# Trunk layer with gated linear attention, memory cross-attention, pooling and branch mixing

A Trainium2 kernel in Tile, and a series of changes to it. Each change is traced through the code, then its result is given.

The kernel normalises prompt and sample rows and projects them with `w_in` as a sequence of seven-product block multiplications, where each fp32 operand is split into a high and a low `float32r` part and `mm3` adds three matmuls in PSUM. Between products, `fill` advances generators that emit the cross-attention, gated linear attention and pooling work in small paced steps, and these pass intermediate results through DRAM scratch tensors. A last phase applies `w_branch` and `w_out`, with a sigmoid gate whose input is loaded from scratch, and writes the outputs. Working tiles come from tagged pools: `ring` has 14 slots, `own` 4, `w2` 8, `ws` 2, and the PSUM tag `pz` 2. The tensor and sync engines keep program order, other engines may be reordered, and tracked dependencies supply every semaphore.

## The inputs

The reference program's inputs, by name, type and shape:

~~~text
x_prompt: float32 [1, 1024, 1024]
x_sample: float32 [8, 1, 1024]
mem_prompt: float32 [1, 256, 1024]
cache_mem_k: float32 [1, 8, 256, 4, 256]
cache_mem_v: float32 [1, 8, 256, 4, 256]
state_gla: float32 [1, 8, 4, 128, 256]
state_pool: float32 [1, 8, 15, 1024]
w_in: float32 [1, 1024, 10256]
w_a2: float32 [1, 16, 512]
b_a: float32 [1, 512]
gla_gain: float32 [1, 1024]
pool_w: float32 [1, 4, 256, 256]
pool_scale: float32 [1, 1024]
w_mk: float32 [1, 1024, 1024]
w_mv: float32 [1, 1024, 1024]
w_branch: float32 [1, 3, 1024, 1024]
w_out: float32 [1, 1024, 1024]
norm_gain: float32 [1, 1024]
final_gain: float32 [1024]
~~~

## The kernel

This version passes the check below. Parts that the changes do not touch are left out, as marked.

~~~python
import math
from contextlib import ExitStack
import concourse.bass as bass
import concourse.tile as tile
from concourse import mybir
from concourse.masks import make_identity
from concourse._compat import with_exitstack
F32 = mybir.dt.float32
F32R = mybir.dt.float32r
I32 = mybir.dt.int32
U8 = mybir.dt.uint8
BF16 = mybir.dt.bfloat16
AF = mybir.ActivationFunctionType
ALU = mybir.AluOpType
AX = mybir.AxisListType
P = 128
D = 1024
T = 1024
NS = 8
TT = T + NS
NK = D // P
NH = 4
DK = 128
DV = 256
NM = 256
EPS = 1e-6
TAU = 16.0
CH = ((0, 384), (384, 384), (768, 264))
HT = TT // 2
QT = HT // 2
CT = 256
GATE = 16
NE = 30
NR = 14
WORK_A, WORK_B = 503.0, 100.0
WINDOWS = (2, 4, 8, 16)
HIST = 15
O_Q, O_K, O_V, O_G, O_A, O_U, O_PG, O_XQ, O_XG, O_M = (
    0, 512, 1024, 2048, 3072, 3088, 4112, 5136, 6160, 7184)
EW = 1032
EXP_LN_SET = 6
@with_exitstack
def trunk_kernel(ctx: ExitStack, tc: tile.TileContext,
                 x_p, x_s, mem, ck, cv, st_gla, st_pool, w_in, w_a2, b_a, gla_gain,
                 pool_w, pool_scale, w_mk, w_mv, w_branch, w_out, norm_gain, final_gain,
                 y_p, y_s, o_mk, o_mv, o_gla_p, o_pool_p, o_gla_s, o_pool_s):
    nc = tc.nc
    x_p, x_s, mem = x_p[0], x_s[:, 0, :], mem[0]
    ck, cv, st_gla, st_pool = ck[0], cv[0], st_gla[0], st_pool[0]
    w_in, w_a2, b_a, gla_gain = w_in[0], w_a2[0], b_a[0], gla_gain[0]
    pool_w, pool_scale, w_mk, w_mv = pool_w[0], pool_scale[0], w_mk[0], w_mv[0]
# ... lines 52 to 57 left out
    def exp_ln_table():
        load = nc.scalar.add_instruction(mybir.InstLoadActFuncSet(
            act_func_set_id=EXP_LN_SET, name=nc.get_next_instruction_name(), engine=nc.scalar.engine,
            ins=[], outs=[]))
        for i in table["others"]:
            tc.add_manual_dep(load.ins, i.ins.name, nosync, reason="table set")
        table["load"], table["others"] = load, []
    def act(out, x, func, **kw):
        i = nc.scalar.activation(out, x, func, **kw)
        if func in (AF.Sigmoid, AF.Silu):
            table["others"].append(i)
            for e in table["exps"]:
                tc.add_manual_dep(i.ins, e.ins.name, nosync, reason="table set")
        else:
            tc.add_manual_dep(i.ins, table["load"].ins.name, nosync, reason="table set")
            table["new"].append(i)
        return i
    def other_table():
        table["exps"], table["new"] = table["new"], []
    exp_ln_table()
    cp = ctx.enter_context(tc.tile_pool(name="cp", bufs=1))
    dr = ctx.enter_context(tc.tile_pool(name="dr", bufs=1, space=bass.MemoryType.DRAM))
    ep = ctx.enter_context(tc.tile_pool(name="ep", bufs=NE))
    wk = ctx.enter_context(tc.tile_pool(name="wk", bufs=1))
    ps = ctx.enter_context(tc.tile_pool(name="ps", bufs=1, space=bass.MemoryType.PSUM))
    ctx.enter_context(tc.manual_schedule(engines={nc.tensor.engine, nc.sync.engine}))
    def PX():
        return ps.tile([P, 512], F32, tag="px", name="px", bufs=6)
    def PZ():
        return ps.tile([P, 512], F32, tag="pz", name="pz", bufs=2)
    def shaped(t, shape):
        n = math.prod(shape)
        t = t[:, :n]
        if len(shape) == 2:
            t = t.rearrange("p (a b) -> p a b", a=shape[0])
        elif len(shape) == 3:
            t = t.rearrange("p (a b c) -> p a b c", a=shape[0], b=shape[1])
        return t
    def E(shape, dt=F32, name="e"):
        return shaped(ep.tile([P, EW], dt, tag="e", name=name), shape)
    def R(shape, dt=F32, name="r"):
        return shaped(wk.tile([P, 512], dt, tag="ring", name=name, bufs=NR), shape)
    def V(shape, dt=F32, name="v"):
        return shaped(wk.tile([P, 512], dt, tag="own", name=name, bufs=4), shape)
    def RAW(name):
        return wk.tile([P, 4, CT], F32, tag="raw", name=name, bufs=3)
    def W2(name, dt=F32R):
        return wk.tile([P, 4, P], dt, tag="w2", name=name, bufs=8)
    def Q(name):
        return wk.tile([P, QT], F32, tag="q", name=name, bufs=5)
    def tiny(w, name="t", bufs=8):
        return wk.tile([P, 16], F32, tag="t", name=name, bufs=bufs)[:, :w]
    ident = cp.tile([P, P], F32, name="ident")
    make_identity(nc, ident)
    nmask = cp.tile([P, P], U8, name="nmask")
# ... lines 113 to 117 left out
    zeros = cp.tile([P, P], F32, name="zeros")
    nc.gpsimd.memset(zeros, 0.0)
    smask = cp.tile([P, CT], BF16, name="smask")
    nc.gpsimd.memset(smask, 1.0)
    nc.gpsimd.memset(smask.rearrange("p (c t) -> p c t", t=64)[:, :, 0:1], 0.0)
    epst = cp.tile([P, 4], F32, name="epst")
# ... lines 124 to 126 left out
    vec = cp.tile([P, 32], F32, name="vec")
# ... lines 128 to 131 left out
    def vectors():
        t = PZ()
        nc.tensor.transpose(t[:, :32], rows[:32], ident[:32, :32])
        nc.vector.tensor_copy(vec, t[:, :32])
    ngain, ggain, pscale, bav = vec[:, 0:8], vec[:, 8:16], vec[:, 16:24], vec[:, 24:28]
    rc = cp.tile([P, 4, 16], F32, name="rc")
# ... lines 138 to 144 left out
    sel = cp.tile([P, 4, NS], F32, name="sel")
# ... lines 146 to 151 left out
    pm = cp.tile([P, 2, NS, 32], F32, name="pm")
    nc.vector.memset(pm, 0.0)
    qm = pm[:, 0]
    w2 = cp.tile([P, 512], F32, name="w2")
    nc.vector.memset(w2, 0.0)
    ssq = cp.tile([P, 16], F32, name="ssq")
    nc.vector.memset(ssq, 1.0)
    smp = cp.tile([P, 33 * NS], F32, name="smp")
    brs = [cp.tile([P, NK, NS], F32, name=f"brs{n}") for n in range(3)]
    als = cp.tile([P, NS], F32, name="als")
    S_XQ, S_Q, S_K, S_V, S_U = 0, 8, 12, 16, 24
    def smp_of(j, n=1):
        return smp[:, NS * j:NS * (j + n)].rearrange("p (a b) -> p a b", a=n)
    def scratch(n, name, shape):
        return [dr.tile(list(shape), F32, name=f"{name}{i}") for i in range(n)]
    PAIR = (P, 4, HT)
# ... lines 168 to 177 left out
    def split(dst_hi, dst_lo, src, scale=None):
        if scale is None:
            last["hi"] = nc.scalar.activation(dst_hi, src, AF.Copy)
            last["lo"] = nc.vector.tensor_tensor(dst_lo, src, dst_hi.bitcast(F32), op=ALU.subtract)
        else:
            nc.scalar.activation(dst_hi, src, AF.Copy, scale=scale)
            nc.vector.scalar_tensor_tensor(dst_lo, src, scale, dst_hi.bitcast(F32), op0=ALU.mult, op1=ALU.subtract)
    def split_r(src, shape, name, scale=None):
        hi, lo = R(shape, F32R, name + "h"), R(shape, F32R, name + "l")
        split(hi, lo, src, scale)
        return hi, lo
    def split_in(x, shape, name, scale=None):
        hi, lo = R(shape, F32R, name + "h"), x.bitcast(F32R)
        split(hi, lo, x, scale)
        return hi, lo
    def mm3(out, lh, ll, rh, rl, start, stop, more=False):
        nc.tensor.matmul(out, lhsT=lh, rhs=rh, start=start, stop=False, skip_group_check=more)
        nc.tensor.matmul(out, lhsT=lh, rhs=rl, start=False, stop=False, skip_group_check=more)
        nc.tensor.matmul(out, lhsT=ll, rhs=rh, start=False, stop=stop, skip_group_check=more)
    def rstd_of(ssq, inv_n, parts=P):
        n = ssq.shape[-1]
        v = tiny(n, "rv")[:parts]
        r = tiny(n, "rr")[:parts]
        q = tiny(n, "rq")[:parts]
        nc.vector.tensor_scalar(v, ssq, inv_n, EPS, op0=ALU.mult, op1=ALU.add)
        act(r, v, AF.Ln)
        act(r, r, AF.Exp, scale=-0.5)
        nc.vector.tensor_tensor(q, r, r, op=ALU.mult)
        nc.vector.tensor_tensor(q, q, v, op=ALU.mult)
        nc.vector.tensor_scalar(q, q, -0.5, 1.5, op0=ALU.mult, op1=ALU.add)
        nc.vector.tensor_tensor(r, r, q, op=ALU.mult)
        return r
    xs_t = E([D], name="xs")[:NS]
    nc.sync.dma_start(out=xs_t, in_=x_s)
    x_t, memx = [], []
    def load_x(tb):
        x_t.append(E([D], name=f"x{tb}"))
        nc.sync.dma_start(out=x_t[tb], in_=x_p[tb * P:(tb + 1) * P, :])
    for tb in range(4):
        load_x(tb)
    wa = R([NK, 32], name="wa")
    nc.vector.memset(wa, 0.0)
    def small_loads():
        nc.sync.dma_start(out=wa[:, :, :GATE], in_=w_in[:, O_A:O_A + GATE].rearrange("(k p) n -> p k n", p=P))
        for j in range(4):
            nc.sync.dma_start(out=w2[32 * j:32 * j + GATE], in_=w_a2)
    ORDER = (2, 0, 1)
    class Pair:
        def __init__(self, src, dst, s0=None, gated=None):
            self.src, self.dst, self.s0, self.gated, self.raw = src, dst, s0, gated, [None, None]
        def load(self, i):
            raw = RAW("raw")
            nc.sync.dma_start(out=raw, in_=self.src.rearrange("(k p) n -> p k n", p=P)[:, 4 * i:4 * i + 4])
            self.raw[i] = raw
        def operands(self):
            lo, hi = self.raw
            a11, a12, a21, a22 = lo[:, :, :P], hi[:, :, :P], lo[:, :, P:], hi[:, :, P:]
            def of(x, y, op, s=None):
                s = wk.tile([P, 4, P], F32, tag="ws", name="ws", bufs=2) if s is None else s
                nc.vector.tensor_tensor(s, x, y, op=op)
                return s
            def parts(src, name):
                h, l = W2(name + "h"), W2(name + "l")
                split(h, l, src)
                return h, l
            yield parts(a11, "a11")
            yield parts(a12, "a12")
            s1 = of(a21, a22, ALU.add)
            s2 = of(s1, a11, ALU.subtract)
            yield parts(s2, "s2")
            yield parts(s1, "s1")
            yield parts(of(a11, a21, ALU.subtract), "s3")
            yield parts(of(a12, s2, ALU.subtract, s2), "s4")
            yield parts(a22, "a22")
    def cols_of(off):
        return w_in[:, off:off + 2 * P]
    pairs = []
    for off, dst, s0, n in ((O_XQ, xq_raw, S_XQ, 4), (O_Q, q_scr, S_Q, 2), (O_K, k_scr, S_K, 2),
                            (O_V, v_scr4, S_V, 4), (O_U, u_scr, S_U, 4)):
# ... lines 257 to 261 left out
    NPAIR = len(pairs)
    seq = [(0, 0)]
    for i in range(NPAIR):
        seq += [(i, j) for j in range(1, 5)]
        if i + 1 < NPAIR:
            seq.append((i + 1, 0))
        seq += [(i, 5), (i, 6)]
    RIGHT = ("11", "21", "t2", "t1", "t3", "22", "t4")
    AHEAD = 3
    left, prep = {}, {"n": 0}
    def prepare(n):
        while prep["n"] < min(n + 1, len(seq)):
            i, j = seq[prep["n"]]
            p = pairs[i]
            if j == 0:
                p.gen = p.operands()
            left[i, j] = next(p.gen)
            if (i, j) == (0, 1):
                pairs[1].load(0)
            if j == 4 and i + 1 < NPAIR:
                pairs[i + 1].load(1)
            elif j == 6 and i + 2 < NPAIR:
                pairs[i + 2].load(0)
            prep["n"] += 1
# ... lines 286 to 290 left out
    for a in range(2):
        memx.append(E([D], name=f"memx{a}"))
        nc.sync.dma_start(out=memx[a], in_=mem[a * P:(a + 1) * P, :])
    memT = []
    def mem_transposed():
        for k2 in range(NK // 2):
            t = PZ()
            for j in range(2):
                for a in range(2):
                    k = 2 * k2 + j
                    nc.tensor.transpose(t[:, j * NM + a * P: j * NM + (a + 1) * P], memx[a][:, k * P:(k + 1) * P], ident)
            memT.append(R([2, NM], name="memT"))
            nc.vector.tensor_copy(memT[k2].rearrange("p j m -> p (j m)"), t)
    def mem_weights(n):
        h, o = divmod(n, 2)
        raw = [R([2, DV], name="wm") for _ in range(4)]
        for i in range(4):
            nc.sync.dma_start(out=raw[i], in_=(w_mk, w_mv)[o][i * 256:(i + 1) * 256, h * DV:(h + 1) * DV]
                              .rearrange("(k p) n -> p k n", p=P))
        return raw
# ... lines 311 to 327 left out
    def norm_rows(ts, cols):
        for j, x in enumerate(ts):
            m = x.shape[0]
            jk = E([D], name="junk")
            nc.scalar.activation(jk[:m], x, AF.Square, accum_out=ssq[:m, cols + j:cols + j + 1])
        r = rstd_of(ssq[:, cols:cols + len(ts)], 1.0 / D)
        for j, x in enumerate(ts):
            m = x.shape[0]
            if j % 2:
                nc.scalar.activation(x, x, AF.Copy, scale=r[:m, j:j + 1])
            else:
                nc.vector.tensor_scalar(x, x, r[:m, j:j + 1], None, op0=ALU.mult)
# ... lines 340 to 352 left out
    def sample_columns(ts, i, h):
        tv = ts.rearrange("p (k b) -> p k b", b=NS)
        for k2 in range(4):
            nc.vector.tensor_tensor(h[k2][:, :, 512:HT], tv[:, 2 * k2:2 * k2 + 2, 4 * i:4 * i + 4],
                                    ngain[:, 2 * k2:2 * k2 + 2, None].to_broadcast([P, 2, 4]), op=ALU.mult)
# ... lines 358 to 371 left out
    def operand(name, k, src):
        hi, lo = (E([2, HT], F32R, name=f"o{name}{k}{j}") for j in range(2))
        split(hi, lo, src)
        ops.setdefault(name, []).append((hi, lo))
    def product(acc, n, start):
        i, j = seq[n]
        lh, ll = left[i, j]
        for c in range(2):
            for k in range(4):
                hi, lo = ops[RIGHT[j]][k // 2]
                rh, rl = (x[:, k % 2, c * QT:(c + 1) * QT] for x in (hi, lo))
                mm3(acc[c][:, :QT], lh[:, k, :], ll[:, k, :], rh, rl, start and k == 0, k == 3, not start)
            yield c
# ... lines 385 to 387 left out
        def saved(acc, c, name):
            r = Q(name)
            nc.scalar.activation(r, acc[c][:, :QT], AF.Copy)
            return r
        def piece(t, h, c):
            return t[:, h, c * QT:(c + 1) * QT]
        def diagonal(x, e):
            if e == 0:
                return x[:, 0:16].rearrange("p (a b) -> p a b", b=4)[:, 0:4:3]
            return x[:, 4:12].rearrange("p (a b) -> p a b", b=4)
# ... lines 398 to 410 left out
        def gate(t, h):
            if p.gated:
                act(t[:, h], t[:, h], AF.Silu)
        def mixed(e):
            if p.gated:
                n, g = p.gated
                for i in range(2):
                    ch, hf = divmod((0, 3, 1, 2)[2 * e + i], 2)
                    p.mix[e].append(loaded(mix_scr[n][g][:, ch, 512 * hf:512 * hf + 512], [512], "mix"))
# ... lines 420 to 469 left out
    def chunk_of(scr, c):
        return scr[:, c // 2:4:2, (c % 2) * CT:(c % 2 + 1) * CT]
    def mix_chunk(n, h, c):
        return mix_scr[n][h][:, :, c * CT:(c + 1) * CT]
    def loaded(src, shape, name, alloc=None):
        t = (alloc or R)(shape, name=name)
        nc.sync.dma_start(out=t, in_=src)
        return t
    def column0(t, d):
        return t.rearrange("p (i d j r) -> p i d j r", i=2, d=2, j=4)[:, :, d, :, 0]
    def perm8(ap):
        return ap.rearrange("p (i j) -> p i j", i=2)
    cross = {}
    def cross_load(h):
        cross["raw", h] = [loaded(mkv_scr[o][h], [2, DV], "mkv") for o in range(2)]
    def cross_memory(h):
        mk, mv = cross["raw", h]
        t = PZ()
        for i in range(2):
            for a in range(2):
                nc.tensor.transpose(t[:, i * NM + a * P:i * NM + (a + 1) * P], mk[:, a, i * P:(i + 1) * P], ident)
        cross["mk", h] = split_r(t.rearrange("p (i m) -> p i m", i=2), [2, NM], "mkT")
        cross["mv", h] = split_in(mv, [2, DV], "mvs")
    def cross_fetch(h, c):
        cross["xq", h, c] = loaded(chunk_of(xq_raw[h], c), [2, CT], "xq")
    def cross_queries(h, c):
        cross["q", h, c] = split_in(cross["xq", h, c], [2, CT], "xqs", 1.0 / 16.0)
    def cross_scores(h, c):
        xh, xl = cross["q", h, c]
# ... lines 499 to 504 left out
        nm = tiny(2, "nm")
        nc.vector.tensor_reduce(nm, t.rearrange("p (j m) -> p j m", j=2), axis=AX.X, op=ALU.max, negate=True)
        p = R([2, NM], name="p")
        sm = tiny(2, "sm")
# ... lines 509 to 514 left out
    def cross_weights(h, c):
        p = cross["p", h, c]
        t = PZ()
        for a in range(2):
            for j in range(2):
                nc.tensor.transpose(t[:, (2 * a + j) * P:(2 * a + j + 1) * P], p[:, j, a * P:(a + 1) * P], ident)
        cross["pT", h, c] = split_r(t.rearrange("p (a t) -> p a t", a=2), [2, CT], "pT")
    def cross_values(h, c):
        ph, pl_ = cross["pT", h, c]
        vh, vl = cross["mv", h]
        g = R([2, CT], name="xo")
        t = PZ()
        for i in range(2):
            cs = slice(i * P, (i + 1) * P)
            for a in range(2):
                mm3(t[:, i * CT:(i + 1) * CT], vh[:, a, cs], vl[:, a, cs], ph[:, a], pl_[:, a], a == 0, a == 1)
        nc.scalar.activation(g, t.rearrange("p (i t) -> p i t", i=2), AF.Copy)
        nc.gpsimd.dma_start(out=mix_chunk(2, h, c), in_=g)
    def cross_sample(h):
        xs = tiny(16, "xs").rearrange("p (i b) -> p i b", i=2)
        nc.vector.tensor_scalar(xs, smp_of(S_XQ + 2 * h, 2), 1.0 / 16.0, None, op0=ALU.mult)
        t = PZ()
        for i in range(2):
            nc.tensor.transpose(t[:NS, i * P:(i + 1) * P], xs[:, i], ident)
        qn = R([DV], name="qn")
        nc.scalar.activation(qn[:NS], t[:NS, :DV], AF.Copy)
        nc.gpsimd.dma_start(out=xq_scr[h], in_=qn[:NS])
        yield 1.2
        sc = wk.tile([P, 16], F32, tag="sc", name="sc", bufs=2)
        for b2 in range(4):
            qb = V([2, DV], name="qb")
            nc.gpsimd.dma_start(out=qb, in_=xq_scr[h][2 * b2:2 * b2 + 2].partition_broadcast(P))
            for bb in range(2):
                b = 2 * b2 + bb
                kc = loaded(ck[b, :, h, :].rearrange("(a p) d -> p a d", p=P), [2, DV], "kc", V)
                for a in range(2):
                    nc.vector.tensor_tensor_reduce(kc[:, a, :], kc[:, a, :], qb[:, bb, :],
                                                   scale=1.0, scalar=0.0, op0=ALU.mult, op1=ALU.add,
                                                   accum_out=sc[:, a * NS + b:a * NS + b + 1])
            yield 2.2
        yield 0.5
        yield 0.5
        yield 0.5
        t = PZ()
        for a in range(2):
            nc.tensor.transpose(t[:NS, a * P:(a + 1) * P], sc[:, a * NS:(a + 1) * NS], ident)
        nm = tiny(1, "nm")[:NS]
        nc.vector.tensor_reduce(nm, t[:NS, :NM], axis=AX.X, op=ALU.max, negate=True)
        p = R([NM], name="ps")[:NS]
        sm = tiny(1, "sm")[:NS]
# ... lines 565 to 573 left out
        def own_values(i):
            return [loaded(cv[4 * i + j, :, h, :].rearrange("(a p) d -> p a d", p=P), [2, DV], "vc", V) for j in range(4)]
        vc = own_values(0)
        yield 1.2
        yield 0.5
        cs = R([2, DV], name="cs")
        for i in range(2):
# ... lines 581 to 585 left out
            nc.scalar.activation(cs[:, i], t[:, :DV], AF.Copy)
            vc = own_values(1) if i == 0 else None
            yield 1.2
            yield 0.5
# ... lines 590 to 597 left out
    def cross_steps():
        def scores(n):
            cross_scores(n // 4, n % 4)
        def memory(n):
            if n % 4 == 0:
                cross_memory(n // 4)
        def weights(n):
            cross_weights(n // 4, n % 4)
        def values(n):
            cross_values(n // 4, n % 4)
        samples = chain_of(cross_sample(h) for h in range(NH))
        cross_load(0)
        cross_memory(0)
# ... lines 611 to 614 left out
        for s in range(16 + 2):
            if s < 16:
# ... lines 617 to 620 left out
                if s + 2 < 16:
                    cross_fetch(*divmod(s + 2, 4))
            if s % 4 == 2 and s < 14:
                cross_load(s // 4 + 1)
            if s >= 1:
                yield next(samples, 0)
            if 0 <= s - 2:
                values(s - 2)
                yield 1.7
            if s % 4 == 3 and s < 15:
                memory(s + 1)
                yield 2
            if 0 <= s - 1 < 16:
                weights(s - 1)
                yield 1.7
            for _ in range(3):
                if s >= 1:
                    yield next(samples, 0)
        yield from samples
    def chain_of(gens):
        for g in gens:
            yield from g
    gla = {}
    def gate_exps(t, w, h, z, m):
        nc.scalar.activation(z, t, AF.Abs, bias=bav[:, h:h + 1])
        nc.vector.tensor_scalar(m, t, bav[:, h:h + 1], 0.0, op0=ALU.add, op1=ALU.min)
        act(z, z, AF.Exp, scale=-1.0)
        act(z, z, AF.Ln, bias=one_c)
        nc.vector.tensor_tensor(m, m, z, op=ALU.subtract)
    def gla_load(h, c):
        alc = wk.tile([P, CT], F32, tag="alc", name="alc", bufs=2)
        nc.sync.dma_start(out=alc, in_=al_scr[c // 2][:, (c % 2) * CT:(c % 2 + 1) * CT])
        kq = R([2, CT], name="kq")
        for j, scr in enumerate((k_scr, q_scr)):
            nc.sync.dma_start(out=kq[:, j], in_=scr[h // 2][:, 2 * (h % 2) + c // 2, (c % 2) * CT:(c % 2 + 1) * CT])
        gla["in", h, c] = alc, kq
    def gla_gates(h, c):
        alc, kq = gla["in", h, c]
        t = PZ()
        nc.tensor.matmul(t[:, :CT], lhsT=w2[:, h * P:(h + 1) * P], rhs=alc, start=True, stop=True)
        bz = R([2, CT], name="bz")
        b, z = bz[:, 0], bz[:, 1]
# ... lines 663 to 665 left out
        dec = wk.tile([P, 4], F32, tag="dec", name="dec", bufs=3)
        d2 = dec.rearrange("p (c e) -> p c e", e=2)
        act(d2, bl, AF.Exp, scale=1.0 / TAU)
        decp = wk.tile([P, 2], F32, tag="decp", name="decp", bufs=3)
        nc.vector.tensor_tensor(decp, d2[:, :, 0], d2[:, :, 1], op=ALU.mult)
        blp = wk.tile([P, 4], F32, tag="blp", name="blp", bufs=2)
# ... lines 672 to 689 left out
    def gla_within(h, pr):
        c, cs = pr // 2, slice((pr % 2) * P, (pr % 2 + 1) * P)
        v = gla["v", h, c]
        kq, kiqi, _ = gla["g", h, c]
        kt, qd, ki, qi = (x[:, cs] for x in (kq[:, 0], kq[:, 1], kiqi[:, 0], kiqi[:, 1]))
        t = PZ()
        nc.tensor.matmul(t[0:64, 0:P], lhsT=ki[:, 0:64], rhs=qi, start=True, stop=True)
        nc.tensor.matmul(t[64:P, 0:P], lhsT=ki[:, 64:P], rhs=qd, start=True, stop=True)
        nc.tensor.transpose(t[:, P:2 * P], kt, ident)
        for i in range(2):
            nc.tensor.transpose(t[:, (2 + i) * P:(3 + i) * P], v[:, i, cs], ident)
        nc.vector.copy_predicated(t[:, 0:P], nmask, zeros)
        gla["w", h, pr] = split_r(t, [512], "akv")
    def gla_recur(h, pr):
        c, cs = pr // 2, slice((pr % 2) * P, (pr % 2 + 1) * P)
        hi, lo = gla["w", h, pr]
        _, kiqi, decp = gla["g", h, c]
        st = gla.get(("st", h))
        t = PZ()
        td, to = t[:, :DV], t[:, DV:]
        mm3(td, hi[:, P:2 * P], lo[:, P:2 * P], hi[:, 2 * P:], lo[:, 2 * P:], True, True)
        mm3(to, hi[:, :P], lo[:, :P], hi[:, 2 * P:], lo[:, 2 * P:], True, st is None)
        if st is not None:
            nc.tensor.matmul(to, lhsT=kiqi[:, 1, cs], rhs=st, start=False, stop=True)
        s2 = wk.tile([P, DV], F32, tag="st", name="st", bufs=2)
        if st is None:
            nc.vector.tensor_copy(s2, td)
        else:
            nc.vector.scalar_tensor_tensor(s2, st, decp[:, pr % 2:pr % 2 + 1], td, op0=ALU.mult, op1=ALU.add)
        gla["st", h] = s2
        if pr == 7:
            nc.gpsimd.dma_start(out=o_gla_p[h], in_=s2)
        if pr % 2 == 0:
            sq = wk.tile([P, 2], F32, tag="sq", name="sq", bufs=3)
            gla["o", h, c] = R([2, DV], name="on"), sq
        on, sq = gla["o", h, c]
        nc.scalar.activation(on[:, pr % 2], to, AF.Copy)
        nc.scalar.activation(to, to, AF.Square, accum_out=sq[:, pr % 2:pr % 2 + 1])
        if pr % 2:
            r = rstd_of(sq, 1.0 / DV)
            for j in range(2):
                nc.scalar.activation(on[:, j], on[:, j], AF.Copy, scale=r[:, j:j + 1])
    def gla_values(h, c):
        gla["v", h, c] = loaded(chunk_of(v_scr4[h], c), [2, CT], "v")
    def gla_out(h, c):
        on, _ = gla["o", h, c]
        g = R([2, CT], name="go")
        t = PZ()
        for i in range(2):
            for j in range(2):
                nc.tensor.transpose(t[:, i * CT + j * P:i * CT + (j + 1) * P], on[:, j, i * P:(i + 1) * P], ident)
        for i in range(2):
            nc.scalar.activation(g[:, i], t[:, i * CT:(i + 1) * CT], AF.Copy, scale=ggain[:, 2 * h + i:2 * h + i + 1])
        nc.gpsimd.dma_start(out=mix_chunk(0, h, c), in_=g)
    def gla_sample(h):
        t = PZ()
        for i in range(2):
            nc.tensor.transpose(t[:NS, i * P:(i + 1) * P], smp_of(S_V + 2 * h + i)[:, 0], ident)
        vs = R([DV], name="vs")
        nc.scalar.activation(vs[:NS], t[:NS, :DV], AF.Copy)
        nc.gpsimd.dma_start(out=v_scr[h], in_=vs[:NS])
        yield 1
        t = PZ()
        nc.tensor.matmul(t[:, :NS], lhsT=w2[:, h * P:(h + 1) * P], rhs=als, start=True, stop=True)
        z, m = tiny(NS, "gz"), tiny(NS, "gm")
        gate_exps(t[:, :NS], NS, h, z, m)
        dec = wk.tile([P, NS], F32, tag="as", name="as", bufs=2)
        act(dec, m, AF.Exp, scale=1.0 / TAU)
        nc.vector.tensor_scalar(qm[:, :, 0], smp_of(S_Q + h)[:, 0], DK ** -0.5, None, op0=ALU.mult)
        yield 2
        ks = smp_of(S_K + h)[:, 0]
        def fetch(b0):
            s0 = loaded(st_gla[b0:b0 + 2, h].rearrange("b k v -> k b v"), [2, DV], "s0", V)
            vb = V([2, DV], name="vb")
            nc.gpsimd.dma_start(out=vb, in_=v_scr[h][b0:b0 + 2].partition_broadcast(P))
            return s0, vb
        def states(b0, s0, vb):
            for i in range(2):
                b = b0 + i
                nc.scalar.activation(s0[:, i], s0[:, i], AF.Copy, scale=dec[:, b:b + 1])
                nc.vector.scalar_tensor_tensor(s0[:, i], vb[:, i], ks[:, b:b + 1], s0[:, i], op0=ALU.mult, op1=ALU.add)
            nc.gpsimd.dma_start(out=o_gla_s[b0:b0 + 2, h].rearrange("b k v -> k b v"), in_=s0)
            return s0
        os_ = R([2, DV], name="os")
        sq = wk.tile([P, 2], F32, tag="sqs", name="sqs", bufs=2)
        for i in range(2):
            fetched = [fetch(4 * i + b0) for b0 in (0, 2)]
            yield 1
            yield 0.5
            s0 = []
            for b0 in (0, 2):
                s0.append(states(4 * i + b0, *fetched[b0 // 2]))
                yield 1.5
            yield 0.5
            t = PZ()
            for j in range(4):
                nc.tensor.matmul(t[32 * j:32 * j + 32, :DV], lhsT=qm[:, 4 * i + j, :], rhs=s0[j // 2][:, j % 2, :],
                                 start=True, stop=True)
            nc.scalar.activation(os_[:, i], t[:, :DV], AF.Copy)
            nc.scalar.activation(t[:, :DV], t[:, :DV], AF.Square, accum_out=sq[:, i:i + 1])
            yield 1
        r = rstd_of(sq, 1.0 / DV)
        for i in range(2):
            nc.scalar.activation(os_[:, i], os_[:, i], AF.Copy, scale=r[:, i:i + 1])
        yield 1
        yield 0.5
        t = PZ()
        for i in range(2):
            for d in range(2):
                nc.tensor.transpose(t[:, (2 * i + d) * P:(2 * i + d + 1) * P], os_[:, i, d * P:(d + 1) * P], ident)
        for d in range(2):
            nc.vector.tensor_scalar(perm8(brs[0][:, 2 * h + d]), column0(t, d), ggain[:, 2 * h + d:2 * h + d + 1], None,
                                    op0=ALU.mult)
        yield 1.2
    def gla_steps():
        samples = chain_of(gla_sample(h) for h in range(NH))
        N = 16
        gla_load(0, 0)
        gla_load(0, 1)
        gla_gates(0, 0)
        gla_values(0, 0)
        yield 5
        for n in range(N + 1):
            h, c = divmod(n, 4)
            ph, pc = divmod(n - 1, 4)
            if n + 1 < N:
                gla_gates(*divmod(n + 1, 4))
                yield 5
            if n < N:
                gla_within(h, 2 * c)
                yield 2
            if n > 0:
                gla_recur(ph, 2 * pc + 1)
                yield 2
            if n < N:
                gla_within(h, 2 * c + 1)
                yield 2
                if n + 2 < N:
                    gla_load(*divmod(n + 2, 4))
                if n + 1 < N:
                    gla_values(*divmod(n + 1, 4))
                gla_recur(h, 2 * c)
                yield 2
            if n > 0:
                gla_out(ph, pc)
                yield 2
            if n >= 2:
                for _ in range(2):
                    yield next(samples, 0)
        yield from samples
    HALO = 16
    def pool_steps():
        def group_fetch(g):
            raw = loaded(pool_w[g].rearrange("(k p) n -> p k n", p=P), [2, DV], "pwr", V)
            hist = V([DV], name="hist")
            nc.sync.dma_start(out=hist[:NS * HIST], in_=st_pool.rearrange("b j c -> (b j) c")[:, g * DV:(g + 1) * DV])
            return raw, hist
        fetched = group_fetch(0)
        for g, w in enumerate(WINDOWS):
            raw, hist = fetched
            pw = split_r(raw, [2, DV], "pw")
            fetched = group_fetch(g + 1) if g < 3 else None
            us = smp_of(S_U + 2 * g, 2)
            t = PZ()
            for i in range(2):
                nc.tensor.matmul(t[:, i * NS:(i + 1) * NS], lhsT=hist[:NS * HIST, i * P:(i + 1) * P],
                                 rhs=sel[:NS * HIST, g, :], start=True, stop=True)
            for i in range(2):
                nc.tensor.transpose(t[:NS, (1 + i) * P:(2 + i) * P], us[:, i], ident)
            f = tiny(16, "f8").rearrange("p (i b) -> p i b", i=2)
            ds = wk.tile([P, 2, NS], F32, tag="ds", name="ds", bufs=2)
            nc.vector.tensor_tensor(f, t[:, :2 * NS].rearrange("p (i b) -> p i b", i=2), us, op=ALU.add)
            nc.vector.scalar_tensor_tensor(ds, f, 1.0 / w, us, op0=ALU.mult, op1=ALU.subtract)
            hr = R([DV], name="hr")
            nc.scalar.activation(hr[:NS], t[:NS, P:3 * P], AF.Copy)
            nc.gpsimd.dma_start(out=o_pool_s[:, HIST - 1, g * DV:(g + 1) * DV], in_=hr[:NS])
            yield 3
            diffs, us_ = {}, {}
            def rows(c):
                c0 = (c % 2) * CT
                for i in range(2):
                    u = R([HALO + CT], name="u")
                    row = 2 * i + c // 2
                    if c == 0:
                        nc.gpsimd.memset(u[:, :HALO], 0.0)
                    elif c == 2:
                        nc.sync.dma_start(out=u[:, :HALO], in_=u_scr[g][:, row - 1, 512 - HALO:512])
                    if c % 2:
                        nc.sync.dma_start(out=u, in_=u_scr[g][:, row, c0 - HALO:c0 + CT])
                    else:
                        nc.sync.dma_start(out=u[:, HALO:], in_=u_scr[g][:, row, c0:c0 + CT])
                    us_[c, i] = u
            def windows(c):
                n = HALO + CT
                diff = R([2, CT], name="df")
                for i in range(2):
                    u = us_[c, i]
                    s, step = u, 1
                    while step < w:
                        s2 = R([n], name="sw")
                        lo = 2 * step - 1
                        nc.vector.tensor_tensor(s2[:, lo:n], s[:, lo:n], s[:, lo - step:n - step], op=ALU.add)
                        s, step = s2, 2 * step
                    u0 = 0
                    if c == 0:
                        u0 = 16
                        f = tiny(16, "f")
                        nc.vector.tensor_tensor(f, s[:, HALO:HALO + 16], rc[:, g, :], op=ALU.mult)
                        nc.vector.tensor_tensor(diff[:, i, :16], f, u[:, HALO:HALO + 16], op=ALU.subtract)
                    nc.vector.scalar_tensor_tensor(diff[:, i, u0:], s[:, HALO + u0:], 1.0 / w, u[:, HALO + u0:],
                                                   op0=ALU.mult, op1=ALU.subtract)
                diffs[c] = split_r(diff, [2, CT], "df")
            def mixed(c):
                dh, dl = diffs[c]
                gt = R([2, CT], name="po")
                t = PZ()
                for i in range(2):
                    cs = slice(i * P, (i + 1) * P)
                    for k in range(2):
                        mm3(t[:, i * CT:(i + 1) * CT], pw[0][:, k, cs], pw[1][:, k, cs], dh[:, k], dl[:, k], k == 0, k == 1)
                for i in range(2):
                    nc.scalar.activation(gt[:, i], t[:, i * CT:(i + 1) * CT], AF.Copy, scale=pscale[:, 2 * g + i:2 * g + i + 1])
                nc.gpsimd.dma_start(out=mix_chunk(1, g, c), in_=gt)
# ... lines 913 to 924 left out
            for c in range(4):
# ... lines 926 to 929 left out
                mixed(c)
                yield 4 + g if c < 3 else 2
            t = PZ()
            for i in range(2):
# ... lines 934 to 938 left out
    mem = mem_units()
    def mix():
        yield from cross_steps()
        yield from gla_steps()
    class Stream:
        def __init__(self, steps, work, first, last):
            self.steps, self.work, self.first, self.last, self.done, self.over = steps, work, first, last, 0, False
        def run(self, slot):
            while self.done < self.work * (slot - self.first) / (self.last - self.first):
                cost = next(self.steps, None)
                if cost is None:
                    self.over = True
                    break
                self.done += cost
        def rest(self):
            self.done += sum(self.steps)
            assert abs(self.done - self.work) < 9, self.done
    streams = [Stream(mix(), WORK_A, 14 * 2, int(14 * 25.5)), Stream(pool_steps(), WORK_B, int(14 * 25.5), 14 * 36 - 6)]
    state = {"slot": 0}
    def fill():
        s = state["slot"] = state["slot"] + 2
        next(mem, None)
        streams[0].run(s)
        if streams[0].over:
            streams[1].run(s)
    def emit(n, ahead=AHEAD):
        prepare(n + ahead)
        if seq[n] == (28, 0):
            streams[0].rest()
            other_table()
        elif seq[n] == (36, 0):
            streams[1].rest()
        for _ in run_product(n):
            pass
        fill()
# ... lines 974 to 984 left out
    gate_half(0, hA)
    with tc.issue_after(last["hi"].ins), tc.issue_after(last["lo"].ins):
        prepare(0)
        norm_rows(x_t[4:], 8)
# ... lines 989 to 996 left out
    gate_half(1, hB)
    next(mem)
    next(mem)
    t2 = []
    for k in range(2):
        nc.vector.tensor_tensor(hA[k], hB[k], hA[k], op=ALU.subtract)
        t2.append(E([2, HT], name="t2"))
        nc.vector.tensor_tensor(t2[k], hB[k + 2], hA[k], op=ALU.subtract)
# ... lines 1005 to 1024 left out
    def branch_k(n, k):
        hi, lo = E([2, HT], F32R, name=f"bh{n}"), E([2, HT], F32R, name=f"bl{n}")
        for hf in range(2):
            row = br_scr[n][k // 2][:, 2 * (k % 2) + hf]
            raw = loaded(row[:, :512], [512], "brr")
            split(hi[:, hf, :512], lo[:, hf, :512], raw)
        nc.sync.dma_start(out=brs[n][:, k].rearrange("p (h b) -> p h b", h=2),
                          in_=br_scr[n][k // 2][:, 2 * (k % 2):2 * (k % 2) + 2, 512:HT])
        split(hi[:, :, 512:HT], lo[:, :, 512:HT], brs[n][:, k].rearrange("p (h b) -> p h b", h=2))
        return hi.rearrange("p h t -> p (h t)"), lo.rearrange("p h t -> p (h t)")
    units = [(o, n, d) for o, n in enumerate(ORDER) for d in range(NK)]
    inputs = {}
    def fetch(u):
        o, n, d = units[u]
        raw = RAW("wbr").rearrange("p a b -> p (a b)").rearrange("p (k n) -> p k n", k=NK)
        nc.sync.dma_start(out=raw, in_=w_branch[n][:, d * P:(d + 1) * P].rearrange("(k p) n -> p k n", p=P))
        w = []
        for i in range(2):
            h, l = W2("wbh"), W2("wbl")
            split(h, l, raw[:, 4 * i:4 * i + 4])
            w.append((h, l))
        sig = E([TT], name="sig")
        nc.sync.dma_start(out=sig.rearrange("p (h t) -> p h t", h=2), in_=m_scr[n][d // 2][:, 2 * (d % 2):2 * (d % 2) + 2])
        act(sig, sig, AF.Sigmoid)
        acc = None
        if o > 0:
            acc = E([TT], name="acc")
            nc.sync.dma_start(out=acc, in_=acc_scr[o - 1][d])
        inputs[u] = w, sig, acc
    mg, late = [None] * NK, []
    mgs = [cp.tile([P, NK, NS], F32R, name=f"mgs{i}") for i in range(2)]
    def mg_split(d, s):
        hi, lo = E([TT], F32R, name=f"mg{d}h"), E([TT], F32R, name=f"mg{d}l")
        split(hi, lo, s)
        mg[d] = hi, lo
        for x, y in zip((hi, lo), mgs):
            nc.gpsimd.tensor_copy(y[:, d].rearrange("p (h b) -> p h b", h=2),
                                  x.bitcast(F32).rearrange("p (h t) -> p h t", h=2)[:, :, 512:HT])
    wo = {}
    def w_out_unit(k, hf):
        raw = loaded(w_out[k * P:(k + 1) * P, 512 * hf:512 * hf + 512], [512], "wor", V)
        if hf:
            e = E([2, 512], F32R, name="woe")
            hi, lo = e[:, 0], e[:, 1]
        elif k < 3:
            hi, lo = (W2("wo").rearrange("p a b -> p (a b)") for _ in range(2))
        else:
            hi, lo = R([512], F32R, "woh"), R([512], F32R, "wol")
        split(hi, lo, raw)
        wo[k, hf] = hi, lo
    br = {}
    fetch(0)
    for u, (o, n, d) in enumerate(units):
        if d == 0:
            br = [branch_k(n, k) for k in range(NK)]
        if u + 1 < len(units):
            fetch(u + 1)
        w, sig, acc = inputs.pop(u)
        ts = [PX() for _ in CH]
# ... lines 1084 to 1092 left out
        if o < 2:
            nc.gpsimd.dma_start(out=acc_scr[o][d], in_=sig)
        else:
            if d < 5:
                mg_split(d, sig)
            else:
                late.append((d, sig))
            if d >= 2:
# ... lines 1101 to 1108 left out
    fg = E([D], name="fg")
    nc.sync.dma_start(out=fg, in_=final_gain.partition_broadcast(P))
    order = (0, 1, 2, 3, 4, 5, 6, 8, 7)
    for tb in order:
        m = P if tb < 8 else NS
        def tokens(k, i):
            c0 = (tb // 4) * HT + (tb % 4) * P
            return mg[k][i][:, c0:c0 + P] if tb < 8 else mgs[i][:, k]
# ... lines 1117 to 1139 left out
_INS = ['x_prompt', 'x_sample', 'mem_prompt', 'cache_mem_k', 'cache_mem_v', 'state_gla', 'state_pool',
        'w_in', 'w_a2', 'b_a', 'gla_gain', 'pool_w', 'pool_scale', 'w_mk', 'w_mv', 'w_branch', 'w_out',
        'norm_gain', 'final_gain']
_OUTS = [((1, 1024, 1024), 'float32'), ((8, 1, 1024), 'float32'),
# ... lines 1144 to 1146 left out
def kernel(**inputs):
# ... lines 1148 to 1154 left out
    for name in _INS:
        a = _np.ascontiguousarray(inputs[name])
        arrays[f"in_{name}_dram"] = a
        args.append(nc.dram_tensor(f"in_{name}_dram", a.shape, _mybir.dt.from_np(a.dtype), kind="ExternalInput").ap())
    for i, (shape, dtype) in enumerate(_OUTS):
        dt = _mybir.dt.from_np(_np.dtype(dtype))
        args.append(nc.dram_tensor(f"out_{i}_dram", shape, dt, kind="ExternalOutput").ap())
# ... lines 1162 to 1166 left out
~~~

## The check

Each version is built for the chip and then run in the instruction-level simulator with its race detector on. The run must end, and the outputs must be finite and agree with the reference within bounds. A version can fail by a data race (a PSUM bank conflict among them), a semaphore race, a deadlock, NaN or inf, wrong values, a read of memory that it has not written, or a refusal by the build. The simulator fills memory that was never written with NaN and refuses most reads of bytes that still belong to an earlier tile. Tile gives a tile its slot at its first write; tiles of one tag take their slots in the order in which the code first writes them, while other ready work may be reordered; a deadlock over slots is found when the kernel is built.

## Change 1, to the kernel above

~~~diff
--- before.py
+++ after.py
@@ -32,7 +32,7 @@
 GATE = 16
 NE = 30
 NR = 14
-WORK_A, WORK_B = 503.0, 100.0
+WORK_A, WORK_B = 493.0, 108.0
 WINDOWS = (2, 4, 8, 16)
 HIST = 15
 O_Q, O_K, O_V, O_G, O_A, O_U, O_PG, O_XQ, O_XG, O_M = (
@@ -530,7 +530,7 @@
                 mm3(t[:, i * CT:(i + 1) * CT], vh[:, a, cs], vl[:, a, cs], ph[:, a], pl_[:, a], a == 0, a == 1)
         nc.scalar.activation(g, t.rearrange("p (i t) -> p i t", i=2), AF.Copy)
         nc.gpsimd.dma_start(out=mix_chunk(2, h, c), in_=g)
-    def cross_sample(h):
+    def cross_rows(h):
         xs = tiny(16, "xs").rearrange("p (i b) -> p i b", i=2)
         nc.vector.tensor_scalar(xs, smp_of(S_XQ + 2 * h, 2), 1.0 / 16.0, None, op0=ALU.mult)
         t = PZ()
@@ -539,21 +539,34 @@
         qn = R([DV], name="qn")
         nc.scalar.activation(qn[:NS], t[:NS, :DV], AF.Copy)
         nc.gpsimd.dma_start(out=xq_scr[h], in_=qn[:NS])
-        yield 1.2
+    def cross_sample(h):
+        if h == 0:
+            cross_rows(0)
+            yield 1.2
+            yield 0.5
+            yield 0.5
         sc = wk.tile([P, 16], F32, tag="sc", name="sc", bufs=2)
+        def fetch(b2):
+            kc = [loaded(ck[2 * b2 + bb, :, h, :].rearrange("(a p) d -> p a d", p=P), [2, DV], "kc", V) for bb in range(2)]
+            qb = V([2, DV], name="qb")
+            nc.sync.dma_start(out=qb, in_=xq_scr[h][2 * b2:2 * b2 + 2].partition_broadcast(P))
+            return kc, qb
+        kcs, qb = fetch(0)
+        yield 0.5
+        yield 0.5
         for b2 in range(4):
-            qb = V([2, DV], name="qb")
-            nc.gpsimd.dma_start(out=qb, in_=xq_scr[h][2 * b2:2 * b2 + 2].partition_broadcast(P))
             for bb in range(2):
-                b = 2 * b2 + bb
-                kc = loaded(ck[b, :, h, :].rearrange("(a p) d -> p a d", p=P), [2, DV], "kc", V)
+                b, kc = 2 * b2 + bb, kcs[bb]
                 for a in range(2):
                     nc.vector.tensor_tensor_reduce(kc[:, a, :], kc[:, a, :], qb[:, bb, :],
                                                    scale=1.0, scalar=0.0, op0=ALU.mult, op1=ALU.add,
                                                    accum_out=sc[:, a * NS + b:a * NS + b + 1])
-            yield 2.2
-        yield 0.5
-        yield 0.5
+            if b2 < 3:
+                kcs, qb = fetch(b2 + 1)
+                yield 1.2
+            elif h + 1 < NH:
+                cross_rows(h + 1)
+            yield 1
         yield 0.5
         t = PZ()
         for a in range(2):
@@ -627,6 +640,8 @@
             if 0 <= s - 2:
                 values(s - 2)
                 yield 1.7
+            if s >= 1:
+                yield next(samples, 0)
             if s % 4 == 3 and s < 15:
                 memory(s + 1)
                 yield 2
@@ -741,14 +756,17 @@
         for i in range(2):
             nc.scalar.activation(g[:, i], t[:, i * CT:(i + 1) * CT], AF.Copy, scale=ggain[:, 2 * h + i:2 * h + i + 1])
         nc.gpsimd.dma_start(out=mix_chunk(0, h, c), in_=g)
-    def gla_sample(h):
+    def gla_rows(h):
         t = PZ()
         for i in range(2):
             nc.tensor.transpose(t[:NS, i * P:(i + 1) * P], smp_of(S_V + 2 * h + i)[:, 0], ident)
         vs = R([DV], name="vs")
         nc.scalar.activation(vs[:NS], t[:NS, :DV], AF.Copy)
         nc.gpsimd.dma_start(out=v_scr[h], in_=vs[:NS])
-        yield 1
+    def gla_sample(h):
+        if h == 0:
+            gla_rows(0)
+            yield 1
         t = PZ()
         nc.tensor.matmul(t[:, :NS], lhsT=w2[:, h * P:(h + 1) * P], rhs=als, start=True, stop=True)
         z, m = tiny(NS, "gz"), tiny(NS, "gm")
@@ -761,7 +779,7 @@
         def fetch(b0):
             s0 = loaded(st_gla[b0:b0 + 2, h].rearrange("b k v -> k b v"), [2, DV], "s0", V)
             vb = V([2, DV], name="vb")
-            nc.gpsimd.dma_start(out=vb, in_=v_scr[h][b0:b0 + 2].partition_broadcast(P))
+            nc.sync.dma_start(out=vb, in_=v_scr[h][b0:b0 + 2].partition_broadcast(P))
             return s0, vb
         def states(b0, s0, vb):
             for i in range(2):
@@ -833,8 +851,8 @@
             if n > 0:
                 gla_out(ph, pc)
                 yield 2
-            if n >= 2:
-                for _ in range(2):
+            for _ in range(2):
+                if n >= 1:
                     yield next(samples, 0)
         yield from samples
     HALO = 16
@@ -1063,11 +1081,13 @@
     wo = {}
     def w_out_unit(k, hf):
         raw = loaded(w_out[k * P:(k + 1) * P, 512 * hf:512 * hf + 512], [512], "wor", V)
-        if hf:
+        if hf and k < 2:
+            hi, lo = (W2("wo").rearrange("p a b -> p (a b)") for _ in range(2))
+        elif hf:
             e = E([2, 512], F32R, name="woe")
             hi, lo = e[:, 0], e[:, 1]
-        elif k < 3:
-            hi, lo = (W2("wo").rearrange("p a b -> p (a b)") for _ in range(2))
+        elif k < 1:
+            hi, lo = V([512], F32R, "woh"), V([512], F32R, "wol")
         else:
             hi, lo = R([512], F32R, "woh"), R([512], F32R, "wol")
         split(hi, lo, raw)
~~~

The change moves the scratch-row writes into `cross_rows` and `gla_rows`, puts the broadcast reads on the sync queue with a one-step prefetch, re-paces the sample steps, and reassigns tiles in `w_out_unit`. Two things are to be checked: whether the `woh` and `wol` tiles leave every later ring tile a slot, and whether each `xq_scr[h]` and `v_scr[h]` is written before `fetch` reads it.

`w_out_unit` takes `woh` and `wol` from `V` for `k = 0` and from `R` for `k = 1` to `7` when `hf` is 0. That is 14 `ring` tiles against `NR = 14`. The `brr` loads of `branch_k`, made only at `d == 0`, are read only by the split beside them, so they give their slots back. The `wor` loads come from `V`, where `woh` and `wol` leave two of four slots. In the lines shown, the count closes.

`cross_rows(0)` runs in `cross_sample(0)`, and the branch `elif h + 1 < NH:` emits `cross_rows(h + 1)` before `chain_of` enters the next head. `gla_rows` has a single call, `gla_rows(0)` under `if h == 0:`. The code before the change wrote `v_scr[h]` for every head; now heads 1 to 3 have no writer.

`fetch` in `gla_sample(1)` still reads `v_scr[h][b0:b0 + 2].partition_broadcast(P)`: two rows of 256 values for each of 128 partitions, none ever written, so NaN in the simulator. On a chip those rows would not hold head 1's values either, and `states` would carry them into `o_gla_s`.

Verdict: it produces NaN or inf.

Result: the version produced NaN or inf.

~~~text
NonfiniteError: vs1_133 has 65536 nan elements, 100%
~~~

## Change 2, to the kernel above

~~~diff
--- before.py
+++ after.py
@@ -947,7 +947,6 @@
             while self.done < self.work * (slot - self.first) / (self.last - self.first):
                 cost = next(self.steps, None)
                 if cost is None:
-                    self.over = True
                     break
                 self.done += cost
         def rest(self):
@@ -958,9 +957,8 @@
     def fill():
         s = state["slot"] = state["slot"] + 2
         next(mem, None)
-        streams[0].run(s)
-        if streams[0].over:
-            streams[1].run(s)
+        for stream in streams:
+            stream.run(s)
     def emit(n, ahead=AHEAD):
         prepare(n + ahead)
         if seq[n] == (28, 0):
~~~

The change no longer sets or tests the `over` flag, so `fill` runs both streams at every slot and each is paced by its own `first` and `last`. Two things are to be checked: whether `V` and `R` tiles of `pool_steps` can interleave with the tail of `gla_steps` without a circular slot wait, and whether every step of `mix` is emitted before `other_table` runs.

`fill` adds 2 to `slot` and runs stream 0 first. Stream 1 has `first` 357, so it emits nothing before slot 358, where stream 0's target is 503 × 330 / 329 = 504.5. The yields and `WORK_A` are those of a kernel that meets the `assert` in `rest`, so the sum is below 512 and less than 7.5 remains unemitted. Back from the end of `gla_sample(3)`, 1.2 + 0.5 + 1 + 1 + 0.5 + 1.5 + 1.5 = 7.2 reaches the `states` calls, behind the last `fetch`. From there `gla_steps` first-writes no `V` or `R` tile; `os_` was first written at `i = 0`. The tail waits for no such slot of the pool, and of `ring` it holds only `os_`, one of 14 slots. The pool's first `raw` and `hist` can take the slots that `states` frees from the two `vb` tiles. The `raw` and `hist` of `group_fetch(g + 1)`, loaded in the same step, can take the slot that the first `hist` gives back after the `hist` matmul and one that the tail's `s0` tiles give back after their store and matmuls.

At `(28, 0)`, `emit` calls `streams[0].rest()` before `other_table()`, and `sum(self.steps)` drains whatever `run` left. A finished generator returns `None` again, so `run` needs no `over`. Every `Exp` and `Ln` of `mix` is in `table["new"]` when it becomes `table["exps"]`.

Verdict: it passes the check.

Result: the version passed the check.

## Change 3, to the kernel above

~~~diff
--- before.py
+++ after.py
@@ -247,7 +247,7 @@
             yield parts(s2, "s2")
             yield parts(s1, "s1")
             yield parts(of(a11, a21, ALU.subtract), "s3")
-            yield parts(of(a12, s2, ALU.subtract, s2), "s4")
+            yield parts(of(a12, s2, ALU.subtract), "s4")
             yield parts(a22, "a22")
     def cols_of(off):
         return w_in[:, off:off + 2 * P]
~~~

The change gives the `s4` operand its own `ws` tile where it was previously computed in place over `s2`. Two things are to be checked: whether one of the two `ws` slots comes free for the first write of `s4` while `s2` is still held, and whether `s2` keeps its values until both its split and the `s4` subtraction have read them.

The `ws` tiles of one pair are first written in the order `s1`, `s2`, `a11 - a21`, `s4`. The readers of `s1` are the subtraction that makes `s2` and its own split, both ahead of the third write, which takes its slot. At the fourth write the two slots hold `s2` and `a11 - a21`. The latter is read only by the split of operand `s3`, emitted before. That split needs two `w2` tiles; `AHEAD = 3` keeps four pairs in eight slots, and the pair it replaces belongs to a product already emitted. So the split completes without `s4` and leaves a slot. The entry `(i + 1, 0)` in between only splits `a11` and takes no `ws` tile.

`s2` is read by the two instructions of its split and by `of(a12, s2, ALU.subtract)`. That subtraction now writes another tile, so no instruction writes the bytes of `s2` until its slot is released, which depends on all three readers. The next pair's `s1` and `s2` come at `(i + 1, 2)`, after the subtraction at `(i, 5)` and the split of `s4`, and find both slots released.

Verdict: it passes the check.

Result: the version passed the check.
